# A change to a kernel

A Trainium2 kernel in raw Bass. Each change is traced through the code before it is run; then its result is given, and at the end why.

## The inputs

From the reference program:

~~~python
D_MODEL = 1024
BATCH = 1
SEQ = 512
DEPTH = 2
DEC_BATCH = 8
DEC_SEQ = 4
PAST_LEN = 2048
PAGE_SIZE = 128
N_META = 16
N_ATTN = (DEPTH + 1) // 2
N_SSM = DEPTH // 2
WINDOW = 128
BLOCK = WINDOW
HEAD_DIM = 128
ATTN_WIDTH = 2 * D_MODEL
N_HEADS = ATTN_WIDTH // HEAD_DIM
N_KV_HEADS = 4
GQA_GROUP = N_HEADS // N_KV_HEADS
ATTN_PROJ = ATTN_WIDTH + 2 * N_KV_HEADS * HEAD_DIM + ATTN_WIDTH
D_INNER = 2 * D_MODEL
SSM_HEAD_DIM = 64
SSM_HEADS = D_INNER // SSM_HEAD_DIM
D_STATE = 128
SSM_GROUPS = 4
CONV_W = 4
CONV_DIM = D_INNER + 2 * SSM_GROUPS * D_STATE
SSM_PROJ = D_INNER + CONV_DIM + SSM_HEADS
SSM_CHUNK = 128
EPS = 1e-6
kernel_name = "swa_sink_mamba2_interleaved_step"
_drawn_inputs = setup_inputs
def setup_inputs(seed: int = 0) -> dict:
    key = jax.random.key(seed)
    ks = jax.random.split(key, 24)
    f32 = jnp.float32
    w_buf = min(WINDOW, PAST_LEN)
    nrm = lambda k, shape, s=1.0: jax.random.normal(k, shape, f32) * s
    dt0 = jnp.exp(jax.random.uniform(ks[15], (N_SSM, SSM_HEADS), f32) * (math.log(0.1) - math.log(0.001)) + math.log(0.001))
    return {
        "x_prompt": nrm(ks[0], (BATCH, SEQ, D_MODEL)),
        "x_sample": nrm(ks[1], (DEC_BATCH, DEC_SEQ, D_MODEL)),
        "cache_k": nrm(ks[2], (N_ATTN, DEC_BATCH, w_buf, N_KV_HEADS, HEAD_DIM)),
        "cache_v": nrm(ks[3], (N_ATTN, DEC_BATCH, w_buf, N_KV_HEADS, HEAD_DIM)),
        "state_conv": nrm(ks[4], (N_SSM, DEC_BATCH, CONV_W - 1, CONV_DIM)),
        "state_ssm": nrm(ks[5], (N_SSM, DEC_BATCH, SSM_HEADS, SSM_HEAD_DIM, D_STATE), 0.1),
        "meta_tokens": nrm(ks[6], (N_META, D_MODEL)),
        "norm_w": 1.0 + nrm(ks[7], (DEPTH, D_MODEL), 0.02),
        "w_attn_in": nrm(ks[8], (N_ATTN, D_MODEL, ATTN_PROJ), D_MODEL ** -0.5),
        "q_norm_w": 1.0 + nrm(ks[9], (N_ATTN, HEAD_DIM), 0.02),
        "k_norm_w": 1.0 + nrm(ks[10], (N_ATTN, HEAD_DIM), 0.02),
        "attn_sinks": nrm(ks[11], (N_ATTN, N_HEADS), 0.5),
        "w_attn_out": nrm(ks[12], (N_ATTN, ATTN_WIDTH, D_MODEL), ATTN_WIDTH ** -0.5),
        "w_ssm_in": nrm(ks[13], (N_SSM, D_MODEL, SSM_PROJ), D_MODEL ** -0.5),
        "conv_w": nrm(ks[14], (N_SSM, CONV_W, CONV_DIM), CONV_W ** -0.5),
        "conv_b": nrm(ks[16], (N_SSM, CONV_DIM), 0.01),
        "dt_bias": dt0 + jnp.log(-jnp.expm1(-dt0)),
        "a_log": jnp.log(jax.random.uniform(ks[17], (N_SSM, SSM_HEADS), f32, 1.0, 16.0)),
        "d_skip": 1.0 + nrm(ks[18], (N_SSM, SSM_HEADS), 0.02),
        "ssm_norm_w": 1.0 + nrm(ks[19], (N_SSM, D_INNER), 0.02),
        "w_ssm_out": nrm(ks[20], (N_SSM, D_INNER, D_MODEL), D_INNER ** -0.5),
    }
def setup_inputs(seed=0):
    import zlib
    import numpy as np
    out = dict(_drawn_inputs(seed))
    spreads = {}
    factors = {'q_norm_w': 8.0,
     'attn_sinks': 64.0,
     'conv_b': 3.328,
     'd_skip': 15.302,
     'ssm_norm_w': 12.419}
    for name, (base, spread) in spreads.items():
        noise = np.random.default_rng([zlib.crc32(name.encode()), seed]).standard_normal(out[name].shape)
        drawn = base * np.exp(spread * noise) if base else spread * noise
        out[name] = __import__('jax').numpy.asarray(drawn.astype(out[name].dtype))
    for name, factor in factors.items():
        out[name] = (out[name] * factor).astype(out[name].dtype)
    return out
~~~

## The kernel

This version passes the check below. Parts that the changes do not touch are left out, as marked.

~~~python
from contextlib import ExitStack
import numpy as np
import concourse.bass as bass
from concourse import mybir
F32 = mybir.dt.float32
F32R = mybir.dt.float32r
ACT = mybir.ActivationFunctionType
ALU = mybir.AluOpType
P = 128
D_MODEL, SEQ, N_META, DEC_B, DEC_S = 1024, 512, 16, 8, 4
PROMPT = N_META + SEQ
SAMPLE = DEC_B * DEC_S
T = PROMPT + SAMPLE
HALF = T // 2
GROUPS = 4
HEADS = 4
WIDTH = HEADS * P
SSM_H = 8
KM = D_MODEL // P
XBC = 2048 + 2 * WIDTH
EPS = 1e-6
COL = [0, 16, 144, 272, 400, 528]
LEN = [16, 128, 128, 128, 128, 32]
ORDER = [5, 0, 1, 2, 3, 4]
UNITS = len(ORDER)
# ... lines 26 to 29 left out
CONV_OUT = CONV_IN - HALO
W_SLAB = 2048
RAW_SLOTS, HI_SLOTS, LO_SLOTS = 2, 3, 2
LO_PIECE = 512
STATE_SLOTS = 6
# ... lines 35 to 41 stand in the diff
C_END = C_SATT + DEC_B * P + SAMPLE
NEG = -1e30
def shape_constants():
    c = np.zeros((P, C_END), np.float32)
# ... lines 46 to 48 left out
    c[:, C_MASK:C_MASK + 2 * P] = np.where((k > i) & (k <= i + P), 0, NEG)
# ... lines 50 to 75 left out
def plan():
    slabs, halves = [], []
    def add(kind, stage, count, tiles_per_slab):
# ... lines 79 to 103 left out
def build(nc, x_prompt, x_sample, cache_k, cache_v, state_conv, state_ssm, meta_tokens, norm_w,
# ... lines 105 to 110 left out
    n_tiles = {"kv": 2, "out": 8, "q": 4, "gate": 4, "dt": 1, "bc": 2, "x": 4, "z": 4}
    per_slab = {"kv": 2, "out": 4, "q": 2, "gate": 2, "dt": 1, "bc": 2, "x": 2, "z": 2}
    slab_elems = {k: KM * P if k == "dt" else W_SLAB for k in n_tiles}
    def tile_done(kind, stage, tile):
        return half_no[(kind, stage, tile, 1)] + 1
    def slab_done(n):
        kind, stage, i = slabs[n]
        return tile_done(kind, stage, per_slab[kind] * (i + 1) - 1)
    def slab_source(n):
        kind, s, i = slabs[n]
        g = s % GROUPS
        if kind == "out":
            w = w_attn_out if s < GROUPS else w_ssm_out
            v = w[0, g * WIDTH:(g + 1) * WIDTH, i * 512:(i + 1) * 512]
            return [(0, 512, v.rearrange("(k p) n -> p k n", p=P))]
        w = (w_attn_in if s < GROUPS else w_ssm_in)[0].rearrange("(k p) n -> p k n", p=P)
        at = lambda c, n: w[:, :, c:c + n]
        if kind == "kv":
            return [(0, P, at(2048 + g * P, P)), (P, P, at(2560 + g * P, P))]
        if kind == "q":
            return [(0, 256, at(g * WIDTH + i * 256, 256))]
        if kind == "gate":
            return [(0, 256, at(3072 + g * WIDTH + i * 256, 256))]
        if kind == "dt":
            return [(0, 32, at(5120, 32)), (32, 96, at(5024, 96))]
        if kind == "bc":
            return [(0, P, at(4096 + g * P, P)), (P, P, at(4608 + g * P, P))]
        if kind == "x":
            return [(0, 256, at(2048 + g * WIDTH + i * 256, 256))]
# ... lines 140 to 146 stand in the diff
        return buf[:, 0:k * c].rearrange("p (k c) -> p k c", k=k)
    ctx = ExitStack()
    with ctx:
        top = [nc.sbuf_base + -nc.sbuf_base % 32]
        def at(name, shape, dt=F32, offset=None):
            size = int(np.prod(shape[1:])) * 4
            size += -size % 32
            if offset is None:
                offset, top[0] = top[0], top[0] + size
            assert offset + size <= nc.sbuf_usable_end, (name, offset + size)
            where[name] = offset
            return nc.alloc_sbuf_tensor_at(name, shape, dt, offset=offset)
        where = {}
# ... lines 160 to 164 left out
        raw = [at(f"w_raw{i}_buf", [P, W_SLAB]) for i in range(RAW_SLOTS)]
        w_hi_buf = [at(f"w_hi{i}_buf", [P, W_SLAB], F32R) for i in range(HI_SLOTS)]
        w_lo_buf = [at(f"w_lo{i}_buf", [P, W_SLAB], F32R) for i in range(LO_SLOTS)]
        par = at("par", [P, 154])
        ones = at("ones", [P, P])
# ... lines 170 to 179 left out
        gate = at("gate", [P, HEADS, T])
        o = at("o", [P, HEADS, T])
        kn, ksq, rk, kT, kq, vT = (at(n, [P, T]) for n in ("kn", "ksq", "rk", "kT", "kq", "vT"))
# ... lines 183 to 186 left out
        vc = at("vc", [P, DEC_B, P])
        sm = [at(f"sm{i}", [P, DEC_B * P + SAMPLE]) for i in range(2)]
        pT = at("pT", [P, 9 * P])
# ... lines 190 to 197 left out
        es = at("es", [P, 2, 8])
        dsum = at("dsum", [P, 8])
        rden = at("rden", [P, 8])
        og_hi1 = at("og_hi1", [P, HEADS, T], F32R, offset=where["q"])
# ... lines 202 to 209 stand in the diff
        z = at("z", [P, HEADS, T])
        y = at("y", [P, HEADS, T])
        bc = at("bc", [P, 2, T])
        rb = [at(f"rb{i}", [P, CONV_IN]) for i in range(2)]
        rb.append(at("rb2", [P, CONV_IN], offset=where["cst"] + 4 * C_SATT))
# ... lines 215 to 248 left out
        xsum = at("xsum", [P, T], offset=where["vT"])
        sqx = [at(f"sqx{i}", [P, T], offset=where[f"sq{i}"]) for i in range(2)]
        yout = [at(f"yout{i}", [P, 5, P], offset=where["bc"] + 2560 * i) for i in range(2)]
        top[0] = max(top[0], end1)
        pp = ctx.enter_context(nc.psum_tensor("pp", [P, 2, 512], F32))
        pS = ctx.enter_context(nc.psum_tensor("pS", [P, 2, 512], F32))
        pT_ = ctx.enter_context(nc.psum_tensor("pT_", [P, 2, 512], F32))
        pO = ctx.enter_context(nc.psum_tensor("pO", [P, 2, 512], F32))
        flat = lambda t: t[:, :, :].rearrange("p a b -> p (a b)")
        fS, fT, fO = flat(pS), flat(pT_), flat(pO)
        misc = pO[:, 1, :]
# ... lines 260 to 266 stand in the diff
        w_raw = [sem(f"w_raw{i}") for i in range(RAW_SLOTS)]
        w_hi, w_lo = sem("w_hi"), sem("w_lo")
        p_done, p_evac = sem("p_done"), sem("p_evac")
        par_tr, par_ready, ones_ready = sem("par_tr"), sem("par_ready"), sem("ones_ready")
        x_tr, x_ready, h_ready = sem("x_tr"), sem("x_ready"), sem("h_ready")
        sqx_ready, ssx_done, rs_ready = sem("sqx_ready"), sem("ssx_done"), sem("rs_ready")
        ksq_ready, kss_done, rk_ready, k_ready = sem("ksq_ready"), sem("kss_done"), sem("rk_ready"), sem("k_ready")
        kc_in, vc_in, kct_tr, kct_ready = sem("kc_in"), sem("vc_in"), sem("kct_tr"), sem("kct_ready")
        tok_tr, tok_ready, kv_out, cache_out = sem("tok_tr"), sem("tok_ready"), sem("kv_out"), sem("cache_out")
        sq_ready, ssq_done, c_ready = sem("sq_ready"), sem("ssq_done"), sem("c_ready")
        s_done, soft_a, exp_done, p_ready = sem("s_done"), sem("soft_a"), sem("exp_done"), sem("p_ready")
# ... lines 278 to 306 left out
        ident = cst[:, C_ID:C_ID + P]
# ... lines 308 to 335 left out
        def _(sp):
            for i in range(X_PARTS):
                cols = slice(i * D_MODEL // X_PARTS, (i + 1) * D_MODEL // X_PARTS)
                sp.dma_start(xtok[:, 0:4, cols], x_prompt[0].rearrange("(c p) d -> p c d", p=P)[:, :, cols]).then_inc(s_x[i], 16)
            issued = [0]
            def load_slabs(upto):
                while issued[0] < upto:
                    n = issued[0]
                    if n >= RAW_SLOTS:
                        sp.wait_ge(w_hi, n - RAW_SLOTS + 1)
# ... lines 346 to 352 stand in the diff
                dst, src, s = ((kc, cache_k, kc_in), (vc, cache_v, vc_in))[which]
                sp.dma_start(dst[:, :, :], src[0, :, :, g, :].rearrange("b j d -> j b d")).then_inc(s, 16)
            load_cache(0, 0)
            load_slabs(3)
            sp.dma_start(cst[:, P:C_END], consts[:, P:C_END]).then_inc(s_const, 16)
            sp.dma_start(sinks[:, :], attn_sinks[0, :].partition_broadcast(P)).then_inc(s_small, 16)
            for h in range(HEADS):
                src = attn_sinks[0, :].rearrange("(g h) -> h g", h=HEADS)[h]
                sp.dma_start(sink_rows[32 * h:32 * h + 32, :], src.partition_broadcast(32),
                             allow_slow_non_contiguous=True).then_inc(s_small, 16)
            load_cache(0, 1)
            def load_ssm_scalars():
                for half in range(2):
                    src = d_skip[0, :].rearrange("(t e) -> e t", e=2)[half]
                    sp.dma_start(dskip[64 * half:64 * half + 64, :], src.partition_broadcast(64),
                                 allow_slow_non_contiguous=True).then_inc(s_late, 16)
                sp.dma_start(dtb[:, :], dt_bias.rearrange("a h -> h a"),
                             allow_slow_non_contiguous=True).then_inc(s_late, 16)
                sp.dma_start(alog[:, :], a_log.rearrange("a h -> h a"),
                             allow_slow_non_contiguous=True).then_inc(s_late, 16)
            for s in range(GROUPS):
                load_slabs(slab_no[("gate", s, 1)] + 1)
                sp.wait_ge(tok_ready, s + 1)
                for dst, smp, i in ((v_prompt, v_sample, 3), (k_prompt, k_sample, 6)):
                    sp.dma_start(dst[0, 0, :, s, :], tok[:, i, :]).then_inc(kv_out, 16)
# ... lines 378 to 388 left out
                if s in (1, 2):
                    dst, src = ((k_sample, cache_k), (v_sample, cache_v))[s - 1]
                    sp.dma_start(dst[0, :, 0:P - DEC_S], src[0, :, DEC_S:P]).then_inc(cache_out, 16)
# ... lines 392 to 398 left out
            for g in range(GROUPS):
# ... lines 400 to 404 left out
                for c0, w, d0 in ((g * WIDTH, WIDTH, 0), (2048 + g * P, P, WIDTH), (2560 + g * P, P, WIDTH + P)):
                    sp.dma_start(conv_tok[:, d0:d0 + w], sc[:, c0:c0 + w]).then_inc(ci_in, 16)
                rows = lambda t, b: t[0, b, SSM_H * g:SSM_H * (g + 1)].rearrange(
                    "h p n -> (h p) n").rearrange("(t r) n -> r t n", r=P)
                def load_state(b):
# ... lines 410 to 412 left out
                    sp.dma_start(s_in[u % STATE_SLOTS][:, :, :], rows(state_ssm, b)).then_inc(sn_in[u % STATE_SLOTS], 16)
# ... lines 414 to 424 left out
                for c0, w, d0 in ((g * WIDTH, WIDTH, 0), (2048 + g * P, P, WIDTH), (2560 + g * P, P, WIDTH + P)):
                    sp.dma_start(conv_prompt[0, 0, :, c0:c0 + w], conv_new[0:3, d0:d0 + w]).then_inc(cn_out, 16)
                    sp.dma_start(conv_sample[0].rearrange("b k c -> (b k) c")[:, c0:c0 + w],
                                 conv_new[3:27, d0:d0 + w]).then_inc(cn_out, 16)
                load_slabs(slab_no[("z", s, 1)] + 2)
                for b in range(DEC_B):
                    u = DEC_B * g + b
                    sp.wait_ge(sn_done, DEC_B * g + 2 * (b // 2 + 1))
                    sp.dma_start(rows(ssm_sample, b), s_in[u % STATE_SLOTS][:, :, :]).then_inc(sn_out[u % STATE_SLOTS], 16)
# ... lines 434 to 452 left out
            for i in range(2):
                sp.wait_ge(y_out[i], 32 * (KM // 2))
        @block.gpsimd
        def _(pool):
            pool.memset(ones[:, :], 1.0).then_inc(ones_ready, 1)
            pool.memset(eps[:, 0:1], EPS).then_inc(ones_ready, 1)
            pool.memset(eps[:, 1:2], EPS * P).then_inc(ones_ready, 1)
            pool.memset(c_own[:, :], 0.0).then_inc(c_zero, 1)
            done = [0]
            def split_lo(upto):
                while done[0] < upto:
                    n = done[0]
                    m = slab_elems[slabs[n][0]]
                    pool.wait_ge(w_hi, n + 1)
                    if n >= LO_SLOTS:
                        pool.wait_ge(p_done, slab_done(n - LO_SLOTS))
                    for c in range(0, m, LO_PIECE):
                        piece = slice(c, c + LO_PIECE)
                        ins = pool.tensor_tensor(w_lo_buf[n % LO_SLOTS][:, piece], raw[n % RAW_SLOTS][:, piece],
                                                 w_hi_buf[n % HI_SLOTS][:, piece].bitcast(F32), ALU.subtract)
                    ins.then_inc(w_lo, 1)
                    done[0] += 1
            def decay_state(g, u):
                if u >= 2:
                    pool.wait_ge(b_done, UNITS * g + u + 1)
                    pool.wait_ge(st_done, 5 * g + u - 1)
                    k = ORDER[u] - 1
# ... lines 480 to 485 stand in the diff
                if k > 1:
                    pool.wait_ge(sx_ready, k - 1)
                first = sqx[0] if k == 1 else xsum
                pool.tensor_tensor(xsum[:, :], first[:, :], sqx[k % 2][:, :], ALU.add).then_inc(sx_ready, 1)
                if k == 3:
                    split_lo(slab_no[("dt", GROUPS, 0)] + 1)
            for g in range(GROUPS):
                s = GROUPS + g
                split_lo(slab_no[("z", s, 1)] + 1)
                for u, c in enumerate(ORDER):
                    n = LEN[c]
                    if u == (2 if g + 1 < GROUPS else 5):
                        split_lo(slab_no[("z", s, 1)] + 2)
                    if u != 1:
# ... lines 500 to 503 left out
                        pool.tensor_tensor(e, e, a_j, ALU.subtract).then_inc(seg_done, 1)
# ... lines 505 to 510 left out
        def _(act):
            done = [0]
            steps = [0]
            def link(ins):
                steps[0] += 1
                ins.then_inc(act_step, 1)
                act.wait_ge(act_step, steps[0])
            def split_hi(count=1):
                for _ in range(count):
                    n = done[0]
                    m = slab_elems[slabs[n][0]]
                    act.wait_ge(w_raw[n % RAW_SLOTS], raw_target[n])
                    if n >= HI_SLOTS:
                        act.wait_ge(p_done, slab_done(n - HI_SLOTS))
                    act.activation(w_hi_buf[n % HI_SLOTS][:, 0:m], raw[n % RAW_SLOTS][:, 0:m],
                                   ACT.Copy).then_inc(w_hi, 1)
                    done[0] += 1
# ... lines 528 to 543 stand in the diff
                act.wait_ge(h_ready, KM + k + 1)
                if k >= 2:
                    act.wait_ge(sx_ready, max(k - 2, 1))
                act.activation(sqx[k % 2][:, :], x[:, k, :], ACT.Square).then_inc(sqx_ready, 1)
            def norm_scale(layer):
                act.wait_ge(ssx_done, layer + 1)
                v = rs[:, :].rearrange("p (h t) -> p h t", h=2)
                sums = pO[:, :, 0:HALF] if layer else fO[:, X_AT:X_AT + T].rearrange("p (h t) -> p h t", h=2)
# ... lines 552 to 580 stand in the diff
                    act.wait_ge(ssq_done, 4 * s + h - 1)
                act.activation(sq[h % 2][:, :], q[:, h, :], ACT.Square).then_inc(sq_ready, 1)
            def exps(s, u):
                c, v = ORDER[u], UNITS * s + u
                n, cc = LEN[c], colsum(c)
                act.wait_ge(soft_a, v + 1)
# ... lines 587 to 598 left out
            def copy_pT(s, u):
# ... lines 600 to 603 left out
                if c == 5:
                    act.activation(pT[:, 0:1024], fT[:, :], ACT.Copy)
                    act.activation(pT[0:32, 1024:1152], misc[0:32, 64:192], ACT.Copy).then_inc(pt_ready, 1)
                elif c == 0:
                    act.activation(pT[0:16, 0:64], fT[0:16, 0:64], ACT.Copy).then_inc(pt_ready, 1)
                elif c == 1:
                    act.activation(pT[0:16, 0:512], fT[0:16, 0:512], ACT.Copy)
                    act.activation(pT[:, 512:1024], fT[:, 512:1024], ACT.Copy).then_inc(pt_ready, 1)
                else:
                    act.activation(pT[:, 0:1024], fT[:, :], ACT.Copy).then_inc(pt_ready, 1)
            def copy_o(s, u):
                c, v = ORDER[u], UNITS * s + u
                n = LEN[c]
                act.wait_ge(pv_done, v + 1)
                if u == 0 and s:
                    act.wait_ge(p_done, tile_done("out", s - 1, 7))
                act.activation(o[:, :, COL[c]:COL[c] + n],
                               pO[:, 0, 0:4 * n].rearrange("p (h n) -> p h n", h=HEADS),
                               ACT.Copy).then_inc(o_ready, 1)
            for s in range(GROUPS):
                if s:
# ... lines 625 to 631 stand in the diff
                act.wait_ge(kss_done, s + 1)
                v = rk[:, :].rearrange("p (h t) -> p h t", h=2)
                link(act.activation(v, pS[:, :, 0:HALF], ACT.Ln, bias=eps[:, 0:1], scale=1.0 / P))
                act.activation(v, v, ACT.Exp, scale=-0.5).then_inc(rk_ready, 1)
                split_hi()
# ... lines 637 to 641 left out
                act.activation(tok[:, 0:4, :].rearrange("p c d -> p (c d)"), fT[:, 0:512], ACT.Copy)
# ... lines 643 to 645 left out
                act.activation(tok[0:32, 7, :], fT[0:32, 896:1024], ACT.Copy).then_inc(tok_ready, 1)
# ... lines 647 to 664 left out
                for h in range(HEADS):
                    if h == (2 if s + 1 < GROUPS else 0):
                        copy_pT(s, UNITS - 1)
                    act.wait_ge(p_evac, tile_done("gate", s, h))
                    act.activation(gate[:, h, :], gate[:, h, :], ACT.Silu).then_inc(silu_ready, 1)
                copy_o(s, UNITS - 1)
                act.wait_ge(s_done, UNITS * (s + 1))
                for h in range(HEADS):
                    act.wait_ge(og_ready, 4 * s + h + 1)
                    act.activation(og_hi1[:, h, :], gate[:, h, :], ACT.Copy).then_inc(og_hi, 1)
                exp_tables()
            act.wait_ge(s_late, 64)
            link(act.activation(aexp[:, :], alog[:, :], ACT.Exp))
            act.activation(aneg[:, :], aexp[:, :], ACT.Copy, scale=-1.0).then_inc(neg_a, 1)
# ... lines 679 to 686 left out
            act.wait_ge(p_evac, tile_done("dt", GROUPS, 0))
# ... lines 688 to 693 left out
            def silu_conv(g, i):
# ... lines 695 to 698 left out
                dst = bc[:, i, :] if i < 2 else xc[:, i - 2, :]
# ... lines 700 to 704 left out
                if i == 1:
# ... lines 706 to 710 left out
                    act.activation(c_own[:, (DEC_B - 1) * step:], bc[:, 1, PROMPT + last_b:T],
                                   ACT.Copy).then_inc(c_own_ready, 1)
# ... lines 713 to 721 left out
            def load_a(g, u):
# ... lines 723 to 730 left out
                src = a_scratch[SSM_H * g:SSM_H * (g + 1), COL[c]:COL[c] + n]
                act.dma_start(seg[i % 2][0:n, :, 0:n], src.partition_broadcast(n)).then_inc(e_in[i % 2], 16)
            def load_ec(g, u):
# ... lines 734 to 738 left out
                src = a_scratch[SSM_H * g:SSM_H * (g + 1), COL[c]:COL[c] + P].rearrange("(t e) n -> e t n", e=2)
# ... lines 740 to 746 left out
            for g in range(GROUPS):
# ... lines 748 to 770 left out
                if g == 0:
# ... lines 772 to 776 left out
                    for n, c0, c1 in ((P, 1, 5), (16, 0, 1), (SAMPLE, 5, 6)):
                        ins = act.activation(wend[0:n, c0:c1, :], wend[0:n, c0:c1, :], ACT.Exp)
# ... lines 779 to 791 left out
                for b in range(DEC_B):
                    ins = act.activation(bmask[:, b, :], b_parts[:, :].bitcast(F32), ACT.Copy,
                                         scale=cst[0:STACK, C_BTOK + b:C_BTOK + b + 1])
                ins.then_inc(bmask_ready, 1)
                for b in range(DEC_B):
# ... lines 797 to 809 left out
                    act.activation(sT[b % 4][:, :], pO[:, b % 2, :], ACT.Copy).then_inc(sT_ready, 1)
                split_hi()
                act.wait_ge(yo_done, 3 * g + 2)
                act.activation(sT[1][:, :], pT_[:, 1, :], ACT.Copy).then_inc(yo_copied, 1)
# ... lines 814 to 822 left out
                for t in range(HEADS):
                    act.wait_ge(p_evac, tile_done("z", s, t))
                    act.activation(z[:, t, N_META:T], z[:, t, N_META:T], ACT.Silu).then_inc(silu_ready, 1)
                def square_y(part):
                    for t in range(HEADS):
                        act.wait_ge(yz_ready, 8 * g + 4 * part + t + 1)
                        act.activation(xc[:, t, part_of(part)], z[:, t, part_of(part)], ACT.Square).then_inc(sqy_ready, 1)
# ... lines 830 to 847 left out
                act.activation(sT[0][:, :], pS[:, 1, :], ACT.Copy).then_inc(fs_ready, 1)
            assert done[0] == len(slabs), (done[0], len(slabs))
            for t in range(KM):
# ... lines 851 to 853 left out
                src = fS if t % 2 == 0 else fT
                act.activation(yout[t % 2][:, 0:4, :].rearrange("p c d -> p (c d)"), src[:, 0:512], ACT.Copy)
                act.activation(yout[t % 2][0:32, 4, :], src[0:32, 512:640], ACT.Copy).then_inc(yout_ready, 1)
        @block.tensor
        def _(pe):
            def project(kind, s, tile, half):
                j = half_no[(kind, s, tile, half)]
                per = per_slab[kind]
                n = slab_no[(kind, s, tile // per)]
# ... lines 863 to 869 stand in the diff
                elif j >= 2:
                    pe.wait_ge(p_evac, j - 1)
                hi = slab_view(w_hi_buf[n % HI_SLOTS], kind)
                lo = slab_view(w_lo_buf[n % LO_SLOTS], kind)
                cols = slice((tile % per) * P, (tile % per + 1) * P)
                tk = span(kind, s, half)
                if kind == "out":
                    depth = HEADS
                    a_hi, a_lo = (og_hi1, og_lo1) if s < GROUPS else (y_hi, y_lo)
# ... lines 879 to 885 stand in the diff
                            done = 4 * s if s < GROUPS else 4 * GROUPS + 8 * (s - GROUPS) + 4 * half
                            pe.wait_ge(og_hi, done + k + 1)
                            pe.wait_ge(og_lo, done + k + 1)
                    elif (kind, s) == ("dt", GROUPS) and half == 0:
                        pe.wait_ge(h_ready, KM + k + 1)
                    pe.matmul(dst, hi[:, k, cols], a_hi[:, k, tk], start=(k == 0), stop=False)
                    pe.matmul(dst, hi[:, k, cols], a_lo[:, k, tk], start=False, stop=False)
                    mm = pe.matmul(dst, lo[:, k, cols], a_hi[:, k, tk], start=False, stop=(k == depth - 1))
                mm.then_inc(p_done, 1)
            def tile_of(kind, s, tile):
# ... lines 896 to 906 stand in the diff
                for half in range(2):
                    mm = pe.matmul(pO[:, half, 0:HALF], ones[:, :], xsum[:, half * HALF:(half + 1) * HALF],
                                   start=True, stop=True)
                mm.then_inc(ssx_done, 1)
# ... lines 911 to 935 stand in the diff
                dst = fS if k % 2 == 0 else fT
                if k % (KM // X_PARTS) == 0:
                    pe.wait_ge(s_x[k // (KM // X_PARTS)], 16)
# ... lines 939 to 949 stand in the diff
                for c in range(1, 5):
                    pe.matmul(misc[:, colsum(c) + h:colsum(c) + h + 1], src[:, COL[c]:COL[c] + P],
                              ones[:, 0:1], start=True, stop=True)
                pe.matmul(misc[0:16, 17 + h:18 + h], src[:, 0:16], ones[:, 0:1], start=True, stop=True)
                pe.matmul(misc[32 * h:32 * h + 32, 16:17], src[:, PROMPT:T], ones[:, 0:1],
                          start=True, stop=True).then_inc(ssq_done, 1)
            def scores(s, u):
                c, v = ORDER[u], UNITS * s + u
                n = LEN[c]
                if u == 0:
                    pe.wait_ge(k_ready, s + 1)
                    pe.wait_ge(p_evac, tile_done("q", s, 3))
                    pe.wait_ge(kct_ready, s + 1)
                if v:
                    pe.wait_ge(soft_a, v)
                if c == 5:
# ... lines 966 to 970 left out
                    pe.matmul(misc[:, 32:64], lhs, kq[:, PROMPT:T], start=True, stop=True).then_inc(s_done, 1)
# ... lines 972 to 1000 left out
            def values(s, u):
# ... lines 1002 to 1007 left out
                if c == 5:
                    dst = pO[:, 0, 0:P]
                    for b in range(DEC_B):
                        pe.matmul(dst, vc[:, b, :], pT[:, b * P:(b + 1) * P], start=(b == 0), stop=False)
                    mm = pe.matmul(dst, tok[0:32, 5, :], pT[0:32, 1024:1152], start=False, stop=True)
                elif c == 0:
                    mm = pe.matmul(pO[:, 0, 0:64], tok[0:16, 4, :], pT[0:16, 0:64], start=True, stop=True)
                else:
                    first = keys_of(c)[1] - P
                    v0 = tok[0:16, 4, :] if c == 1 else tok[:, c - 2, :]
                    pe.matmul(pO[:, 0, :], v0, pT[0:first, 0:512], start=True, stop=False)
                    mm = pe.matmul(pO[:, 0, :], tok[:, c - 1, :], pT[:, 512:1024], start=False, stop=True)
                mm.then_inc(pv_done, 1)
# ... lines 1021 to 1045 stand in the diff
                pe.wait_ge(kct_ready, s + 1)
                for c in range(1, 5):
                    pe.transpose(fT[:, (c - 1) * P:c * P], vT[:, COL[c]:COL[c] + P], ident)
                pe.transpose(fT[0:16, 512:640], vT[:, 0:16], ident)
                pe.transpose(fT[0:32, 640:768], vT[:, PROMPT:T], ident)
                pe.transpose(fT[:, 768:896], kT[:, COL[4]:COL[4] + P], ident)
                pe.transpose(fT[0:32, 896:1024], kT[:, PROMPT:T], ident).then_inc(tok_tr, 1)
# ... lines 1053 to 1082 left out
            def part_a(g, u):
                c, v = ORDER[u], UNITS * g + u
                n = LEN[c]
                cols = slice(COL[c], COL[c] + n)
# ... lines 1087 to 1143 left out
            def part_b(g, u):
                c, v = ORDER[u], UNITS * g + u
                n = LEN[c]
                cols = slice(COL[c], COL[c] + n)
                pe.wait_ge(xw_done, v + 1)
                if c:
# ... lines 1150 to 1154 left out
                    for e in range(SSM_H):
                        r, c0 = 64 * (e % 2), e // 2 * P
# ... lines 1157 to 1171 left out
            def sum_y(g, part):
                tk = part_of(part)
# ... lines 1174 to 1267 left out
            def result(t):
                pe.wait_ge(p_evac, tile_done("out", STAGES - 1, t))
                dst = fS if t % 2 == 0 else fT
# ... lines 1271 to 1278 left out
                pe.transpose(dst[0:32, 512:640], x[:, t, PROMPT:T], ident).then_inc(yt_done, 1)
# ... lines 1280 to 1287 left out
        def _(dve):
            steps = [0]
            def link(ins):
                steps[0] += 1
                ins.then_inc(dve_step, 1)
                dve.wait_ge(dve_step, steps[0])
            def split_x(layer, k):
                link(dve.tensor_scalar(h_hi[:, k, :], x[:, k, :], norm_c(layer, k), None, ALU.mult))
                dve.scalar_tensor_tensor(h_lo[:, k, :], x[:, k, :], norm_c(layer, k),
                                         h_hi[:, k, :].bitcast(F32), ALU.mult, ALU.subtract).then_inc(h_ready, 1)
# ... lines 1298 to 1304 stand in the diff
                    dve.tensor_tensor(dst[:, tk], bank(kind, s, tile, half), rs[:, tk],
                                      ALU.mult).then_inc(p_evac, 1)
            def add_out(s, tile, halves=(0, 1)):
                for half in halves:
# ... lines 1309 to 1318 stand in the diff
                n, cc, b = rows_of(c), colsum(c), v % 2
                dve.wait_ge(s_done, v + 1)
                dve.wait_ge(c_ready, s + 1)
                if v >= 2:
                    dve.wait_ge(t_done, v - 1)
                if c == 5:
                    dve.tensor_tensor_reduce(sm[b][:, 0:1024], fS, cst[:, C_SATT:C_SATT + 1024], 1.0, 2 * NEG,
                                             ALU.add, ALU.max, mx[:, b, 0:1])
                    link(dve.tensor_tensor_reduce(sm[b][:, 1024:1056], misc[:, 32:64],
# ... lines 1328 to 1332 left out
                else:
                    _, nk, m0 = keys_of(c)
                    for h in range(HEADS):
                        ins = dve.tensor_tensor_reduce(sm[b][0:n, h * 256:h * 256 + nk], fS[0:n, h * 256:h * 256 + nk],
# ... lines 1337 to 1344 left out
                dve.tensor_tensor(ds[0:n, b, 0:w], sink, msk[0:n, 0:w], ALU.subtract).then_inc(soft_a, 1)
            def normalise(s, u):
# ... lines 1347 to 1352 left out
                for h in range(w):
                    p = sm[b][:, :] if c == 5 else sm[b][0:n, h * 256:h * 256 + keys_of(c)[1]]
                    ins = dve.tensor_scalar(p, p, rden[0:n, h:h + 1], None, ALU.mult)
                ins.then_inc(p_ready, 1)
            for s in range(GROUPS):
# ... lines 1358 to 1365 left out
                dve.tensor_scalar(kq[:, :], kT[:, :], qw, None, ALU.mult).then_inc(k_ready, 1)
                for h in range(HEADS):
                    scaled(q[:, h, :], "q", s, h)
                dve.wait_ge(p_evac, tile_done("q", s, 3))
                dve.tensor_copy(qs[:, :].rearrange("p (h t) -> p h t", h=HEADS), q[:, :, PROMPT:T]).then_inc(qs_ready, 1)
                rest = [(t, half) for t in range(4) for half in range(2)]
                def evac_gate():
                    t, half = rest.pop(0)
                    tk = slice(half * HALF, (half + 1) * HALF)
                    dve.tensor_tensor(gate[:, t, tk], bank("gate", s, t, half), rs[:, tk],
                                      ALU.mult).then_inc(p_evac, 1)
# ... lines 1377 to 1390 left out
                if s + 1 < GROUPS:
                    dve.wait_ge(ksq_ready, s + 1)
# ... lines 1393 to 1422 left out
            for half in range(2):
                tk = slice(half * HALF, (half + 1) * HALF)
# ... lines 1425 to 1457 left out
            def conv_tap(g, i, tap):
# ... lines 1459 to 1474 left out
                ins = dve.scalar_tensor_tensor(w[:, 0:CONV_OUT], r[:, tap:tap + CONV_OUT], conv_wc(tap, ct),
# ... lines 1476 to 1483 left out
            def conv_last(g):
# ... lines 1485 to 1487 left out
                def taps(c0, c1):
                    ins = dve.tensor_scalar(w[:, c0:c1], r[:, c0:c1], conv_wc(0, ct), None, ALU.mult)
                    for tap in range(1, 4):
                        link(ins)
                        ins = dve.scalar_tensor_tensor(w[:, c0:c1], r[:, tap + c0:tap + c1], conv_wc(tap, ct),
# ... lines 1493 to 1564 left out
            def add_skip(g, u):
                c, v = ORDER[u], UNITS * g + u
                n = LEN[c]
                cols = slice(COL[c], COL[c] + n)
# ... lines 1569 to 1584 left out
            def gate_y(g, part):
                dve.wait_ge(d_done, 5 * (g + 1) - 1 + part)
                tk = part_of(part)
# ... lines 1588 to 1590 left out
            def norm_y(g, part):
                tk = part_of(part)
# ... lines 1593 to 1597 left out
            def low_y(g, part, tiles=range(HEADS)):
                tk, done = part_of(part), 8 * g + 4 * part
# ... lines 1600 to 1604 left out
            for g in range(GROUPS):
# ... lines 1606 to 1654 left out
                if g == 0:
# ... lines 1656 to 1661 left out
                    for i in range(2):
# ... lines 1663 to 1665 left out
                        ins = dve.tensor_tensor(dec_in[:, i, :, :], a_s.unsqueeze(2).to_broadcast([32, 16, DEC_B]),
# ... lines 1667 to 1680 left out
                def evac_z():
                    t, half = part.pop(0)
                    tk = span("z", s, half)
# ... lines 1684 to 1690 left out
                for pair in range(DEC_B // 2):
                    for i in range(2):
                        dve.wait_ge(outer_done, DEC_B * g + 2 * pair + i + 1)
                        for b in (2 * pair, 2 * pair + 1):
                            for t in (2 * i, 2 * i + 1):
                                st = s_in[(DEC_B * g + b) % STATE_SLOTS][:, t, :]
                                c0 = (t % 2) * 256 + (b % 2) * P
                                ins = dve.scalar_tensor_tensor(st, st, dec_s[:, 4 * g + t, b:b + 1],
# ... lines 1699 to 1744 left out
    for i, shape in enumerate(_OUTS):
# ... lines 1746 to 1750 left out
~~~

## The check

Each version is built for the chip and then run in the instruction-level simulator with its race detector on. The run must end, and the outputs must be finite and agree with the reference within bounds. A version can fail by a data race, a semaphore race, a deadlock, NaN or inf, wrong values, a read of memory that it has not written, or a refusal by the build. The simulator fills memory that was never written with NaN and refuses most reads of bytes that still belong to an earlier tile.

## Change 1, to the kernel above

~~~diff
--- before.py
+++ after.py
@@ -35,7 +35,8 @@
 EARLY = COL[4]
 X_AT = 512 - COL[4]
 X_PARTS = 4
-SQUARE_ORDER = [1, 2, 3, 4, 0, 5]
+ROW_AT = {0: (4, 32), 1: (0, 0), 2: (1, 0), 3: (2, 0), 4: (3, 0), 5: (4, 0)}
+SQUARED = [1, 2, 3, 0]
 STACK = 3 * SAMPLE
 C_ID, C_MASK, C_CAUS, C_SMASK, C_LAST, C_BTOK, C_BEND, C_SUM4, C_RESET, C_SATT = np.cumsum(
     [0, 128, 256, 128, 32, 32, 8, 8, SAMPLE, T]).tolist()
@@ -140,7 +141,7 @@
         return [(0, 256, at(g * WIDTH + i * 256, 256))]
     raw_count, raw_target = [0] * RAW_SLOTS, []
     for n in range(len(slabs)):
-        raw_count[n % RAW_SLOTS] += 16 * len(slab_source(n))
+        raw_count[n % RAW_SLOTS] += 16 * (len(slab_source(n)) if n else 1)
         raw_target.append(raw_count[n % RAW_SLOTS])
     def slab_view(buf, kind):
         k, c = {"out": (4, 512), "dt": (8, P)}.get(kind, (8, 256))
@@ -202,8 +203,9 @@
         og_lo1 = at("og_lo1", [P, HEADS, T], F32R, offset=where["o"])
         ssum = at("ssum", [P, 8])
         end1 = top[0]
-        xtok = at("xtok", [P, 6, D_MODEL], offset=where["gate"])
+        xtok = at("xtok", [P, 5, D_MODEL], offset=where["gate"])
         tsq = [at(f"tsq{i}", [P, D_MODEL], offset=where["q"] + 4 * D_MODEL * i) for i in range(2)]
+        vsq = at("vsq", [P, D_MODEL], offset=where["pT"])
         partok = at("partok", [P, 2, P], offset=where["tok"])
         top[0] = base
         xc = at("xc", [P, HEADS, T])
@@ -260,7 +262,9 @@
         def sem(name):
             return ctx.enter_context(nc.semaphore(name))
         s_ident, s_const, s_par, s_small = sem("ident_in"), sem("const_in"), sem("par_in"), sem("small_in")
-        s_late = sem("late_in")
+        s_late, s_norm = sem("late_in"), sem("norm_in")
+        raw_first, first_hi, first_lo = sem("raw_first"), sem("first_hi"), sem("first_lo")
+        sum4_ready = sem("sum4_ready")
         s_x = [sem(f"x_in{i}") for i in range(X_PARTS)]
         s_xs = sem("xs_in")
         tsq_ready = sem("tsq_ready")
@@ -346,7 +350,8 @@
                         sp.wait_ge(w_lo, n - RAW_SLOTS + 1)
                     dst = slab_view(raw[n % RAW_SLOTS], slabs[n][0])
                     for c0, w, src in slab_source(n):
-                        sp.dma_start(dst[:, :, c0:c0 + w], src).then_inc(w_raw[n % RAW_SLOTS], 16)
+                        landed = raw_first if n == 0 and c0 == 0 else w_raw[n % RAW_SLOTS]
+                        sp.dma_start(dst[:, :, c0:c0 + w], src).then_inc(landed, 16)
                     issued[0] += 1
             load_slabs(2)
             def load_cache(g, which):
@@ -480,6 +485,15 @@
                     st = state[:, :].rearrange("p (e d) -> p e d", e=SSM_H)
                     by = ealast[:, k, SSM_H * g:SSM_H * (g + 1)].unsqueeze(2).to_broadcast([P, SSM_H, 64])
                     pool.tensor_tensor(st, st, by, ALU.mult).then_inc(decayed, 1)
+            for i, (rounded, ready) in enumerate(((first_hi, first_lo), (w_hi, w_lo))):
+                cols = slice(i * P, (i + 1) * P)
+                lo, src, hi = (slab_view(b[0], "kv") for b in (w_lo_buf, raw, w_hi_buf))
+                pool.wait_ge(rounded, 1)
+                for k in range(0, KM, 4):
+                    ins = pool.tensor_tensor(lo[:, k:k + 4, cols], src[:, k:k + 4, cols],
+                                             hi[:, k:k + 4, cols].bitcast(F32), ALU.subtract)
+                ins.then_inc(ready, 1)
+            done[0] = 1
             split_lo(slab_no[("out", GROUPS - 1, 1)] + 1)
             for k in range(1, KM - 2):
                 pool.wait_ge(sqx_ready, k + 1)
@@ -528,16 +542,17 @@
             def exp_tables():
                 act.preload_act_table_set("natural_log_exp_and_others")
             act.dma_start(ident, consts[:, C_ID:C_ID + P]).then_inc(s_ident, 16)
-            act.dma_start(xtok[0:16, 4, :], meta_tokens).then_inc(s_xs, 16)
-            act.dma_start(xtok[0:32, 5, :], x_sample.rearrange("b s d -> (b s) d")).then_inc(s_xs, 16)
-            for src, r0, n, j in (
-                (conv_w[0].rearrange("k (t c) -> (k t) c", c=P), 0, 96, 0),
-                (conv_b.rearrange("a (t c) -> (a t) c", c=P), 96, 24, 0),
-                (q_norm_w, 120, 1, 0), (k_norm_w, 121, 1, 0),
-                (norm_w.rearrange("l (t c) -> (l t) c", c=P), 0, 16, 1),
-                (ssm_norm_w.rearrange("a (t c) -> (a t) c", c=P), 16, 16, 1),
+            act.dma_start(xtok[0:32, 4, :], x_sample.rearrange("b s d -> (b s) d")).then_inc(s_xs, 16)
+            act.dma_start(xtok[32:48, 4, :], meta_tokens).then_inc(s_xs, 16)
+            for src, r0 in ((norm_w.rearrange("l (t c) -> (l t) c", c=P), 0),
+                            (ssm_norm_w.rearrange("a (t c) -> (a t) c", c=P), 16)):
+                act.dma_start(partok[r0:r0 + 16, 1, :], src).then_inc(s_norm, 16)
+            for src, r0, n in (
+                (conv_w[0].rearrange("k (t c) -> (k t) c", c=P), 0, 96),
+                (conv_b.rearrange("a (t c) -> (a t) c", c=P), 96, 24),
+                (q_norm_w, 120, 1), (k_norm_w, 121, 1),
             ):
-                act.dma_start(partok[r0:r0 + n, j, :], src).then_inc(s_par, 16)
+                act.dma_start(partok[r0:r0 + n, 0, :], src).then_inc(s_par, 16)
             exp_tables()
             act.wait_ge(ones_ready, 3)
             def square_x(k):
@@ -552,29 +567,41 @@
                 link(act.activation(v, sums, ACT.Ln, bias=eps[:, 0:1], scale=1.0 / D_MODEL))
                 act.activation(v, v, ACT.Exp, scale=-0.5).then_inc(rs_ready, 1)
             act.wait_ge(par_tr, 1)
-            act.activation(par[:, 0:122], misc[:, 0:122], ACT.Copy).then_inc(par_ready, 1)
             act.activation(par[:, 122:154], misc[:, 128:160], ACT.Copy).then_inc(par_ready, 1)
-            def square_tokens(c):
-                n, r = LEN[c], {0: 4, 5: 5}.get(c, c - 1)
+            def square_tokens(m):
+                c = SQUARED[m]
+                n = 48 if c == 0 else P
                 for i in range(X_PARTS):
                     act.wait_ge(s_x[i], 16)
                 act.wait_ge(s_xs, 32)
-                m = SQUARE_ORDER.index(c)
                 if m >= 2:
                     act.wait_ge(tsq_ready, m - 1)
-                act.activation(tsq[m % 2][0:n, :], xtok[0:n, r, :], ACT.Square,
+                act.activation(tsq[m % 2][0:n, :], xtok[0:n, ROW_AT[c][0], :], ACT.Square,
                                accum_out=ssum[0:n, c:c + 1]).then_inc(tsq_ready, 1)
-            for k in range(KM):
+            def copy_x(k):
                 act.wait_ge(x_tr, k + 1)
                 src = fS if k % 2 == 0 else fT
                 act.activation(x[:, k, :], src[:, X_AT:X_AT + T], ACT.Copy).then_inc(x_ready, 1)
-                if k >= 4:
-                    square_tokens(k - 3)
-                if k == 6:
-                    split_hi()
+            def round_first(i):
+                act.wait_ge(*((w_raw[0], raw_target[0]) if i else (raw_first, 16)))
+                cols = slice(i * P, (i + 1) * P)
+                act.activation(slab_view(w_hi_buf[0], "kv")[:, :, cols], slab_view(raw[0], "kv")[:, :, cols],
+                               ACT.Copy).then_inc(w_hi if i else first_hi, 1)
+            for k in range(6):
+                copy_x(k)
+            act.wait_ge(par_tr, 2)
+            act.activation(par[:, 0:122], misc[:, 0:122], ACT.Copy).then_inc(par_ready, 1)
             square_tokens(0)
-            square_tokens(5)
+            round_first(0)
+            copy_x(6)
+            square_tokens(1)
+            copy_x(7)
+            round_first(1)
+            done[0] = 1
+            square_tokens(2)
+            square_tokens(3)
             norm_scale(0)
+            split_hi()
             def square_q(s, h):
                 act.wait_ge(p_evac, tile_done("q", s, h))
                 if 4 * s + h >= 2:
@@ -625,7 +652,8 @@
                     split_hi()
                 act.wait_ge(p_evac, tile_done("kv", s, 0))
                 act.activation(ksq[:, :], kn[:, :], ACT.Square).then_inc(ksq_ready, 1)
-                split_hi(1)
+                if s:
+                    split_hi()
                 act.wait_ge(kct_tr, s + 1)
                 act.activation(kcT[:, :, :].rearrange("p b j -> p (b j)"), fT[:, :], ACT.Copy,
                                scale=qw).then_inc(kct_ready, 1)
@@ -863,7 +891,13 @@
                 if tile % per == 0 and half == 0:
                     pe.wait_ge(w_hi, n + 1)
                     pe.wait_ge(w_lo, n + 1)
-                if kind == "dt":
+                if (kind, s, tile) == ("kv", 0, 1):
+                    pe.wait_ge(w_hi, 1)
+                    pe.wait_ge(w_lo, 1)
+                    pe.wait_ge(x_ready, KM)
+                elif (kind, s, tile) == ("q", 0, 0):
+                    pe.wait_ge(p_evac, j - 3)
+                elif kind == "dt":
                     pe.wait_ge(soft_a, UNITS * GROUPS)
                 elif (kind, s, tile) == ("bc", GROUPS, 0):
                     pe.wait_ge(p_evac, j - 3)
@@ -879,7 +913,8 @@
                 else:
                     depth = KM
                     a_hi, a_lo = h_hi, h_lo
-                dst = (pS[:, half, :] if kind == "dt" else pp[:, j % 2, :])[:, 0:tk.stop - tk.start]
+                spare = kind == "dt" or (kind, s, tile) == ("kv", 0, 1)
+                dst = (pS[:, half, :] if spare else pp[:, j % 2, :])[:, 0:tk.stop - tk.start]
                 for k in range(depth):
                     if kind == "out":
                         if tile == 0 and (half == 0 or s >= GROUPS):
@@ -896,11 +931,14 @@
                 for half in range(2):
                     project(kind, s, tile, half)
             def sum_tokens():
-                for c in SQUARE_ORDER:
-                    n = LEN[c]
-                    pe.wait_ge(tsq_ready, SQUARE_ORDER.index(c) + 1)
-                    mm = pe.matmul(fO[:, X_AT + COL[c]:X_AT + COL[c] + n], ssum[0:n, c:c + 1].to_broadcast([n, P]),
-                                   ident[0:n, 0:n], start=True, stop=True)
+                pe.wait_ge(tsq_ready, len(SQUARED))
+                pe.wait_ge(sum4_ready, 1)
+                for c in range(6):
+                    rows = slice(ROW_AT[c][1], ROW_AT[c][1] + LEN[c])
+                    col = c % 5
+                    mm = pe.matmul(fO[:, X_AT + COL[c]:X_AT + COL[c] + LEN[c]],
+                                   ssum[rows, col:col + 1].to_broadcast([LEN[c], P]), ident[rows, rows],
+                                   start=True, stop=True)
                 mm.then_inc(ssx_done, 1)
             def sum_x():
                 pe.wait_ge(sx_ready, KM - 1)
@@ -911,25 +949,22 @@
             def first_tile():
                 hi, lo = slab_view(w_hi_buf[0], "kv"), slab_view(w_lo_buf[0], "kv")
                 tk = [slice(half * HALF, (half + 1) * HALF) for half in range(2)]
-                pe.wait_ge(w_hi, 1)
+                pe.wait_ge(first_hi, 1)
                 for k in range(KM):
                     pe.wait_ge(h_ready, k + 1)
                     for half in range(2):
                         dst = pp[:, half, 0:HALF]
                         pe.matmul(dst, hi[:, k, 0:P], h_hi[:, k, tk[half]], start=(k == 0), stop=False)
                         pe.matmul(dst, hi[:, k, 0:P], h_lo[:, k, tk[half]], start=False, stop=False)
-                pe.wait_ge(par_ready, 2)
-                sum_tokens()
-                pe.wait_ge(w_lo, 1)
+                pe.wait_ge(first_lo, 1)
                 for half in range(2):
                     for k in range(KM):
                         mm = pe.matmul(pp[:, half, 0:HALF], lo[:, k, 0:P], h_hi[:, k, tk[half]],
                                        start=False, stop=(k == KM - 1))
                     mm.then_inc(p_done, 1)
+            pe.wait_ge(ones_ready, 3)
             pe.wait_ge(s_ident, 16)
-            pe.wait_ge(ones_ready, 3)
-            pe.wait_ge(s_par, 96)
-            pe.transpose(misc[:, 0:122], partok[0:122, 0, :], ident[0:122, 0:122])
+            pe.wait_ge(s_norm, 32)
             pe.transpose(misc[:, 128:160], partok[0:32, 1, :], ident[0:32, 0:32]).then_inc(par_tr, 1)
             pe.wait_ge(s_xs, 32)
             for k in range(KM):
@@ -939,11 +974,14 @@
                 if k >= 2:
                     pe.wait_ge(x_ready, k - 1)
                 for c in range(6):
-                    n = LEN[c]
-                    r = {0: 4, 5: 5}.get(c, c - 1)
+                    r, r0 = ROW_AT[c]
+                    rows = slice(r0, r0 + LEN[c])
                     d0 = X_AT + COL[c]
-                    mm = pe.transpose(dst[:, d0:d0 + n], xtok[0:n, r, k * P:(k + 1) * P], ident[0:n, 0:n])
+                    mm = pe.transpose(dst[:, d0:d0 + LEN[c]], xtok[rows, r, k * P:(k + 1) * P], ident[rows, rows])
                 mm.then_inc(x_tr, 1)
+                if k == 5:
+                    pe.wait_ge(s_par, 64)
+                    pe.transpose(misc[:, 0:122], partok[0:122, 0, :], ident[0:122, 0:122]).then_inc(par_tr, 1)
             def sum_q(s, h):
                 pe.wait_ge(sq_ready, 4 * s + h + 1)
                 src = sq[h % 2]
@@ -1021,25 +1059,29 @@
             for s in range(GROUPS):
                 if s == 0:
                     first_tile()
-                tile_of("kv", s, 1)
+                project("kv", s, 1, 0)
+                if s == 0:
+                    pe.wait_ge(par_ready, 2)
+                    sum_tokens()
+                project("kv", s, 1, 1)
                 if s:
                     for t in range(8):
                         tile_of("out", s - 1, t)
-                pe.wait_ge(ksq_ready, s + 1)
-                if s:
-                    pe.wait_ge(soft_a, UNITS * s)
-                else:
-                    pe.wait_ge(x_ready, KM)
-                for half in range(2):
-                    mm = pe.matmul(pS[:, half, 0:HALF], ones[:, :], ksq[:, half * HALF:(half + 1) * HALF],
-                                   start=True, stop=True)
-                mm.then_inc(kss_done, 1)
                 pe.wait_ge(kc_in, 16 * (s + 1))
                 if s:
                     pe.wait_ge(pt_ready, UNITS * s)
                 for b in range(DEC_B):
                     mm = pe.transpose(fT[:, b * P:(b + 1) * P], kc[:, b, :], ident)
                 mm.then_inc(kct_tr, 1)
+                pe.wait_ge(ksq_ready, s + 1)
+                if s:
+                    pe.wait_ge(soft_a, UNITS * s)
+                else:
+                    pe.wait_ge(p_evac, tile_done("kv", 0, 1))
+                for half in range(2):
+                    mm = pe.matmul(pS[:, half, 0:HALF], ones[:, :], ksq[:, half * HALF:(half + 1) * HALF],
+                                   start=True, stop=True)
+                mm.then_inc(kss_done, 1)
                 tile_of("q", s, 0)
                 tile_of("q", s, 1)
                 pe.wait_ge(k_ready, s + 1)
@@ -1298,7 +1340,8 @@
             def bank(kind, s, tile, half):
                 j, tk = half_no[(kind, s, tile, half)], span(kind, s, half)
                 dve.wait_ge(p_done, j + 1)
-                return (pS[:, half, :] if kind == "dt" else pp[:, j % 2, :])[:, 0:tk.stop - tk.start]
+                spare = kind == "dt" or (kind, s, tile) == ("kv", 0, 1)
+                return (pS[:, half, :] if spare else pp[:, j % 2, :])[:, 0:tk.stop - tk.start]
             def scaled(dst, kind, s, tile, parts=(0, 1)):
                 for half in parts:
                     tk = slice(half * HALF, (half + 1) * HALF)
@@ -1309,10 +1352,15 @@
                     tk = span("out", s, half)
                     dve.tensor_tensor(x[:, tile, tk], x[:, tile, tk], bank("out", s, tile, half),
                                       ALU.add).then_inc(p_evac, 1)
-            dve.wait_ge(par_ready, 2)
+            dve.wait_ge(par_ready, 1)
             for k in range(KM):
                 dve.wait_ge(x_ready, k + 1)
                 split_x(0, k)
+            for i in range(X_PARTS):
+                dve.wait_ge(s_x[i], 16)
+            dve.tensor_tensor_reduce(vsq[:, :], xtok[:, 3, :], xtok[:, 3, :], 1.0, 0.0,
+                                     ALU.mult, ALU.add, ssum[:, 4:5]).then_inc(sum4_ready, 1)
+            dve.wait_ge(par_ready, 2)
             dve.wait_ge(rs_ready, 1)
             def soft_max(s, u):
                 c, v = ORDER[u], UNITS * s + u
~~~

### Trace

1. Hunks in order.
   - Constants: `ROW_AT`, `SQUARED` replace `SQUARE_ORDER`.
   - `raw_count`: slab 0 counts one DMA.
   - `xtok` goes from 6 rows to 5; `vsq` is new, over `pT`.
   - Semaphores `s_norm`, `raw_first`, `first_hi`, `first_lo`, `sum4_ready`.
   - SP: the first piece of slab 0 increments `raw_first`.
   - Pool: slab 0's low part in two column halves.
   - ACT: DMAs regrouped, `par` copies split, slab 0 rounded in halves, new order of squares, `split_hi` moved.
   - PE: kv tile 1 of stage 0 goes to `pS`; `sum_tokens` rewritten and moved; a second `par` transpose after k = 5; kct transposes before the ksq sums.
   - DVE: `bank` follows `pS`; chunk 4 is squared on DVE; two `par_ready` waits.

2. Slab 0 loading. Do the counts agree? Its "kv" source has two pieces, at c0 = 0 and c0 = 128. The first gives `raw_first` 16, the second `w_raw[0]` 16, and `raw_target[0]` = 16. Slab 2 adds to `w_raw[0]` only after SP passes `w_hi` >= 1 and `w_lo` >= 1. `round_first(1)` raises `w_hi` after `round_first(0)` on the same FIFO engine, and Pool raises `w_lo` after both halves. So raw[0] is free when slab 2 lands.

3. Half-slab sharing. Can PE read `hi[:, k, 0:P]` while ACT writes columns 128 to 255? The bytes are disjoint: each of the 8 k rows is 256 wide. The low part is read after `first_lo`, which follows k = 0..3 and 4..7 of half 0. Half 1 is read only by kv tile 1, which waits `w_hi` 1 and `w_lo` 1. Both `done[0] = 1` lines make the next slab 1; Pool then waits `w_hi` 2. ACT's `split_hi()` after `norm_scale(0)` rounds slab 1, and the stage-0 call is now under `if s`, so the total is unchanged.

4. Token layout. x_sample is in row 4, partitions 0 to 31; meta is in partitions 32 to 47; both are covered by `s_xs` 32. The transpose for c = 0 uses `xtok[32:48]` and `ident[32:48, 32:48]`, a true identity block on the same row group. c = 5 uses 0:32; c = 4 uses row 3. The square for c = 0 covers n = 48 and fills `ssum[0:48, 0]`; c = 5 reads col 5 % 5 = 0, rows 0:32; c = 0 reads rows 32:48. Columns 1, 2, 3 come from ACT and column 4 from DVE. Every element read has a writer, and `tsq_ready` 4 and `sum4_ready` 1 guard them.

5. Do row tiles collide in a bank? The Trainium skill's PSUM page says writes from different row tiles into one bank × quadrant may collide. c = 0 (row group 1) writes columns 112 to 127, bank 0; c = 5 (row group 0) writes 640 to 671, bank 1. Full-row operations stand between them, and the next k uses the other PSUM tensor. The early `partok[0:32]` transpose goes to `misc`, while the following c = 0 goes to `fS`.

6. `par` in two parts. ACT takes misc 128:160 after `par_tr` 1. PE writes misc 0:122 after k = 5, having waited `x_ready` 4, which ACT raises after that copy. `s_par` 64 covers four DMAs, `s_norm` 32 covers two. DVE starts on `par_ready` 1; `norm_c` is printed only by use, but the norm transpose fills par 122:154, the columns of norm_w and ssm_norm_w. ACT's `par_tr` 2 wait stands after `copy_x(5)`, and PE reaches that transpose needing only `x_ready` 4. No cycle.

7. `sum_tokens` overwrites misc columns 0 to 159 (c = 4 and 5). `par_ready` 2 before it shows both copies are finished. `ssx_done` follows the last matmul, so ACT's read of 112 to 671 is ordered.

8. kv tile 1 in `pS`. With stage 0's j = 0..3 for kv, j = 2 and 3 go to pS halves 0 and 1. `x_ready` 8 shows ACT has left `fS` and `fT`. DVE's `bank` uses the same `spare` test. The q tile then waits `p_evac` j - 3, so 1 for j = 4 and 2 for j = 5: exactly the evacuations of pp[0] and pp[1]. j = 6 waits 5, the evacuation of j = 4. The ksq sums overwrite `pS` after `p_evac` `tile_done("kv", 0, 1)` = 4.

9. Does DVE evacuate kv tile 1 before it waits for `rk_ready`? The lines (1358 to 1365) are left out. At s >= 1 PE issues all "out" tiles before the ksq sums, each under `p_evac` waits, so the order of evacuation there must precede `rk_ready`; nothing printed shows a different order for s = 0.

10. Moved kct transposes. At s = 0 they overwrite `fT`, already cleared by `x_ready` 8. At s >= 1 the `pt_ready` UNITS*s wait remains, and that is ACT's last read of `fT`. ACT's order is ksq square, then `kct_tr`, then `kss_done`; PE supplies kct, then ksq. `kc_in` for stage 0 is issued before `load_slabs(3)` can block. The scale `qw` is ordered by PE's `par_ready` 2 wait before `kct_tr`.

11. Aliases. `xtok` at 5120 elements covers gate and o (4480), kn (to 5040) and 80 elements of ksq. kn is written by DVE after `rs_ready`, behind every token square and PE transpose. `vsq` (1024) fits `pT` (1152); ACT's first `pT` write follows DVE's softmax. `tsq` fits q, 2048 of 2240. `vsq` has SBUF operands all starting at partition 0, and the `tensor_tensor_reduce` argument order matches the softmax call (scale 1.0, initial value 0.0).

12. Start-up cycle check. ACT: copies 0 to 5, par, square 0, `round_first(0)`, copies 6 and 7, `round_first(1)`, squares, norm. PE: transposes 0 to 7, first tile (`first_hi`, h 1 to 8, `first_lo`), kv half 0, sums, kv half 1. DVE: eight splits, then chunk 4. Each wait points to earlier work, in another queue or in its own; tsq reuse waits 1 and 2 at m = 2 and 3.

13. No printed line yields a fault. The riskiest new access is kv tile 1 in `pS`, closed by `x_ready` KM before it and `p_evac` 4 after it. The remaining doubt is the left-out DVE evacuation order and any unseen user of `s_par`. The forecast is a pass.

Verdict before the run: it passes the check (chance of passing: 83 in 100).

### Result

The version passed the check. It also gave the right result on a Trainium2 chip.

## Why change 1 passed

A near version failed with a data race:

~~~text
RaceCondition: Single-core race (core 0)
WRITE(vc_85) without proper synchronization with prior op WRITE(vsq_106) which is DVE instruction #17, but this WRITE is only synchronized with DVE instructions through #0. The current op is SDMA packets on HWDGE queue of SP (qSPDynamicHW) engines 0,1,2,3,4,5,6,7,8,9,10,11,12,13,14,15 (#15 on engine 0).
[cut]
~~~

From that version to this one:

~~~diff
--- before.py
+++ after.py
@@ -206,5 +206,5 @@
         xtok = at("xtok", [P, 5, D_MODEL], offset=where["gate"])
         tsq = [at(f"tsq{i}", [P, D_MODEL], offset=where["q"] + 4 * D_MODEL * i) for i in range(2)]
-        vsq = at("vsq", [P, D_MODEL], offset=where["vc"])
+        vsq = at("vsq", [P, D_MODEL], offset=where["pT"])
         partok = at("partok", [P, 2, P], offset=where["tok"])
         top[0] = base
~~~

The place that broke in the near version was the scratch `vsq`. DVE writes it in the `tensor_tensor_reduce` that squares `xtok[:, 3, :]`, late in start-up, in bytes that belong to another buffer.

In the near version those bytes were `vc`. SP's `load_cache(0, 1)` fills `vc`; the printed waits ahead of it, in `load_slabs`, are on `w_hi` and `w_lo`, and neither follows the reduce. The message names the pair: WRITE(vc_85) by SP's DMA against WRITE(vsq_106), DVE instruction #17, with the DMA ordered only through DVE #0. The two versions differ only in `offset=where["vc"]` against `offset=where["pT"]`.

`pT` is written by ACT in `copy_pT`, not by an early DMA. The printed chain orders it: the reduce increments `sum4_ready`; PE does `pe.wait_ge(sum4_ready, 1)` in `sum_tokens` before the matmuls that raise `ssx_done`; ACT does `act.wait_ge(ssx_done, layer + 1)` in `norm_scale(0)`, ahead of every `copy_pT` in its queue. Size fits too: 1024 elements against 9 * 128 = 1152.

The rule, from the message and the code: a write into shared bytes must be ordered after the completion of the previous owner's write. The chip run also gave the right result for this version; no chip run of the near version is shown.

The trace in hindsight. The forecast was right. Step 12 gives the ACT queue loosely: `square_tokens(1)` stands between `copy_x(6)` and `copy_x(7)`, which does not change its conclusion. Step 11 is the deciding one, since it takes up `vsq` over `pT` and recounts its size correctly, but its order, "ACT's first `pT` write follows DVE's softmax", leans on the waits in `copy_pT` that are left out. The printed proof is shorter: `sum4_ready`, then `ssx_done`, then `norm_scale(0)`. Step 13 named kv tile 1 in `pS` as the riskiest access, while the near version broke at `vsq`. Step 9 rested on left-out DVE lines; the pass settles that the evacuations there neither hang nor race in the simulator, and likewise that no unseen user of `s_par` broke the check.

To carry over. When a change lays a new start-up scratch over an existing buffer, find that buffer's first writer, an early prefetch DMA included, and follow a printed semaphore chain from the scratch's last access to it.
